# A change to a kernel

A Trainium2 kernel in raw Bass. Each change is traced through the code before it is run; then its result is given, and at the end why.

## The inputs

From the reference program:

~~~python
D_MODEL = 1024
BATCH = 1
SEQ = 512
DEPTH = 1
GRID_W = 64
HEAD_DIM = 64
ATTN_HEADS = 8
ATTN_KV_HEADS = 2
ATTN_GROUP = ATTN_HEADS // ATTN_KV_HEADS
ROPE_THETA = 10000.0
Q_BLOCK = 128
HGRN_HEADS = 8
HGRN_KEY_DIM = 64
HGRN_VAL_DIM = 64
HGRN_CHUNK = 32
ATTN_WIDTH = ATTN_HEADS * HEAD_DIM
KV_WIDTH = ATTN_KV_HEADS * HEAD_DIM
HGRN_KW = HGRN_HEADS * HGRN_KEY_DIM
HGRN_VW = HGRN_HEADS * HGRN_VAL_DIM
D_FF = 2816
NORM_EPS = 1e-6
IN_SPLITS = (ATTN_WIDTH, KV_WIDTH, KV_WIDTH, HGRN_KW, HGRN_KW, HGRN_KW, HGRN_VW, HGRN_VW, D_MODEL, D_MODEL)
IN_WIDTH = 3 * KV_WIDTH + ATTN_WIDTH - KV_WIDTH + 3 * HGRN_KW + 2 * HGRN_VW + 2 * D_MODEL
kernel_name = "hybrid_gqa_axial_hgrn2_macaron"
_drawn_inputs = setup_inputs
def setup_inputs(seed: int = 0) -> dict:
    key = jax.random.key(seed)
    ks = jax.random.split(key, 20)
    f32 = jnp.float32
    def w(k, shape, fan_in):
        return jax.random.normal(k, shape, f32) * (fan_in ** -0.5)
    def gain(k, shape):
        return 1.0 + 0.02 * jax.random.normal(k, shape, f32)
    return {
        "x": jax.random.normal(ks[0], (BATCH, SEQ, D_MODEL), f32),
        "ffn1_norm_g": gain(ks[1], (DEPTH, D_MODEL)),
        "ffn1_w_gate": w(ks[2], (DEPTH, D_MODEL, D_FF), D_MODEL),
        "ffn1_w_up": w(ks[3], (DEPTH, D_MODEL, D_FF), D_MODEL),
        "ffn1_w_down": w(ks[4], (DEPTH, D_FF, D_MODEL), D_FF),
        "mix_norm_g": gain(ks[5], (DEPTH, D_MODEL)),
        "w_in": w(ks[6], (DEPTH, D_MODEL, IN_WIDTH), D_MODEL),
        "q_norm_g": gain(ks[7], (DEPTH, HEAD_DIM)),
        "k_norm_g": gain(ks[8], (DEPTH, HEAD_DIM)),
        "hgrn_lb_logits": 0.1 * jax.random.normal(ks[9], (2, DEPTH + 1, HGRN_KW), f32),
        "hgrn_out_norm_g": gain(ks[10], (DEPTH, HGRN_VW)),
        "w_branch_attn": w(ks[11], (DEPTH, ATTN_WIDTH, D_MODEL), ATTN_WIDTH),
        "w_branch_hgrn": w(ks[12], (DEPTH, HGRN_VW, D_MODEL), HGRN_VW),
        "w_out": w(ks[13], (DEPTH, D_MODEL, D_MODEL), D_MODEL),
        "ffn2_norm_g": gain(ks[14], (DEPTH, D_MODEL)),
        "ffn2_w_gate": w(ks[15], (DEPTH, D_MODEL, D_FF), D_MODEL),
        "ffn2_w_up": w(ks[16], (DEPTH, D_MODEL, D_FF), D_MODEL),
        "ffn2_w_down": w(ks[17], (DEPTH, D_FF, D_MODEL), D_FF),
        "final_norm_g": gain(ks[18], (D_MODEL,)),
    }
def setup_inputs(seed=0):
    import zlib
    import numpy as np
    out = dict(_drawn_inputs(seed))
    spreads = {}
    factors = {'ffn1_norm_g': 5.869,
     'mix_norm_g': 5.759,
     'q_norm_g': 8.0,
     'k_norm_g': 8.0,
     'hgrn_lb_logits': 8.0,
     'hgrn_out_norm_g': 8.0,
     'ffn2_norm_g': 7.548,
     'final_norm_g': 2.91}
    for name, (base, spread) in spreads.items():
        noise = np.random.default_rng([zlib.crc32(name.encode()), seed]).standard_normal(out[name].shape)
        drawn = base * np.exp(spread * noise) if base else spread * noise
        out[name] = __import__('jax').numpy.asarray(drawn.astype(out[name].dtype))
    for name, factor in factors.items():
        out[name] = (out[name] * factor).astype(out[name].dtype)
    return out
~~~

## The kernel

This version passes the check below. Parts that the changes do not touch are left out, as marked.

~~~python
from contextlib import ExitStack
import numpy as np
import concourse.bass as bass
from concourse import mybir
F32 = mybir.dt.float32
F32R = mybir.dt.float32r
I32 = mybir.dt.int32
U32 = mybir.dt.uint32
ALU = mybir.AluOpType
ACT = mybir.ActivationFunctionType
AX = mybir.AxisListType
P = 128
D, S, FF = 1024, 512, 2816
HD = 64
NH, NKV = 8, 2
HH = 8
CHUNK = 32
SUPER = 2 * CHUNK
NSUP = S // SUPER
EPS = 1e-6
ROOT_D = D ** -0.5
KT = D // P
FT = FF // P
ST = S // P
# ... lines 25 to 27 left out
PAIRS = HH // 2
# ... lines 29 to 40 left out
V_TILES = {i: w for w, i in enumerate(i for i, (kind, _) in enumerate(PROJ) if kind in ("av", "hi"))}
# ... lines 42 to 46 left out
TILES = 2 * PAIRS
SCRATCH = 2048
ITEMS = 4 * ST
MIX_CONSTS = [("cos", S), ("sin", S), ("keep", S), ("mask", 2 * P), ("head_mean", P)]
MIX_COLS = sum(w for _, w in MIX_CONSTS)
def build(nc, xT_in, up1, down1, proj, gates, branch, wout, up2, down2, mix_const, small_const, gains, gain_row, lb_logits, x_spill, out):
    with ExitStack() as ctx:
        def sb(name, shape, dt=F32):
            return ctx.enter_context(nc.sbuf_tensor(name, shape, dt))
        def sem(name):
            return ctx.enter_context(nc.semaphore(name))
        small = sb("small", [P, 2 * P])
        ones, ident = small[:, 0:P], small[:, P:2 * P]
        gain = sb("gain", [P, 40])
        fac = sb("fac", [P, 2, NSUP, 2])
        gq8 = sb("gq8", [P, 1])
        lbl = sb("lbl", [P, 2, HH])
        lb, one_minus_lb, lb_minus_one = (sb(n, [P, HH]) for n in ("lb", "one_minus_lb", "lb_minus_one"))
        lbt = sb("lbt", [P, 2, HH])
        neg_max, prob_sum = sb("neg_max", [P, ITEMS, 2]), sb("prob_sum", [P, ITEMS, 2])
        inv_sum = sb("inv_sum", [P, ITEMS, 2])
        tok_sum = sb("tok_sum", [P, ST, 2])
        tok_b, tok_v, tok_y, tok_t = (sb(n, [P, ST]) for n in ("tok_b", "tok_v", "tok_y", "tok_t"))
# ... lines 70 to 75 stand in the diff
        w_hi, w_lo = sb("w_hi", [P, W_SLOTS, DW], F32R), sb("w_lo", [P, W_SLOTS, DW], F32R)
        rs = sb("rs", [P, S])
        sq_sum = sb("sq_sum", [P, S])
        sq = sb("sq", [P, S])
        REGION = 110 * 1024
        region_at = nc.sbuf_base
        sb("region", [P, REGION // 4])
        assert big_at % LINE == 0 and region_at % LINE == 0
        ffn_words = 2 * FT * S
        def at(name, kib, shape, dt=F32):
            n = 4 * int(np.prod(shape[1:]))
            assert kib * 1024 + n <= REGION, name
            return nc.alloc_sbuf_tensor_at(name, shape, dt, offset=region_at + int(kib * 1024))
        assert ffn_words * 4 <= 88 * 1024
        g_hi, g_lo = at("g_hi", 0, [P, FT, S], F32R), at("g_lo", 44, [P, FT, S], F32R)
        rs_t = at("rs_t", 94, [P, S])
        gn, sg, un = at("gn", 88, [P, S]), at("sg", 90, [P, S]), at("un", 92, [P, S])
        x_tok = at("x_tok", 94, [P, ST, D])
        out_gain = xT[:, 0:2, :].rearrange("p a b -> p (a b)")
        forget = at("forget", 0, [P, HH, S])
        yb = at("yb", 0, [P, 2 * PAIRS, S], F32R)
        ya_hi, ya_lo = at("ya_hi", 16, [P, 4, S], F32R), at("ya_lo", 24, [P, 4, S], F32R)
        hq, hgate = at("hq", 32, [P, 4, S]), at("hgate", 40, [P, 4, S])
        v_h = at("v_h", 48, [P, ST, S])
        consts = at("consts", 56, [P, MIX_COLS])
        c = {}
        col = 0
        for name, width in MIX_CONSTS:
            c[name] = consts[:, col:col + width]
            col += width
# ... lines 106 to 112 stand in the diff
        q_sq, q_ms, q_rs, q_t = (at(n, 87 + 2 * i, [P, S]) for i, n in enumerate(("q_sq", "q_ms", "q_rs", "q_t")))
        silu_tmp = [q_sq, q_ms, q_rs, q_t]
        k_in = [at("k_in0", 64, [P, S]), sq_sum]
        b_cum = [at("b_cum0", 66, [P, S]), at("b_cum1", 68, [P, S])]
        q_pad = [at("q_pad0", 78, [P, 7, S])[:, 0:7:6, :], xT[:, 6:8, :]]
        k_sc = [at("k_sc0", 70, [P, S]), at("k_sc1", 72, [P, S])]
        q_sc, k_end = at("q_sc", 74, [P, S]), at("k_end", 76, [P, S])
        k_nat = [at("k_nat0", 80, [P, ST, P]), at("k_nat1", 88, [P, ST, P])]
        kq_far = at("kq_far", 82, [P, NSUP, 2, CHUNK])
        state = [at("state0", 84, [P, HD, NSUP]), at("state1", 86, [P, HD, NSUP])]
        sc_m = [at("sc_m0", 96, [P, 2, S]), at("sc_m1", 100, [P, 2, S])]
        decay = [at("decay0", 104, [P, S])[:], at("decay1", 106, [P, S])[:]]
        spare = at("spare", 108, [P, 1, S])
        o_ms, o_rs = at("o_ms", 92, [P, S]), at("o_rs", 94, [P, S])
        o_t = at("o_t", 56, [P, S])
        o_u = at("o_u", 58, [P, S])
        m_hi, m_lo = at("m_hi", 66, [P, KT, S], F32R), at("m_lo", 48, [P, KT, S], F32R)
        places = {"x": xT, "hq": hq, "hgate": hgate, "spare": spare, "k_in0": k_in[0][:].unsqueeze(1),
                  "k_in1": k_in[1][:].unsqueeze(1)}
        gate_at = [places[name][:, n, :] for name, n in GATE_PLACES]
        ps = ctx.enter_context(nc.psum_tensor("ps", [P, 8, S], F32))
        UP_BANKS, RES_BANKS, MEAN_BANK, Y_BANKS = (0, 2), 4, 6, (6, 7)
        XT_BANKS, TOK_BANKS = (4, 5, 7), (4, 0)
# ... lines 136 to 140 left out
        hh_done, h_done, mean_done = sem("hh_done"), sem("h_done"), sem("mean_done")
# ... lines 142 to 152 left out
        s_done, nm_done, p_done, pt_done = sem("s_done"), sem("nm_done"), sem("p_done"), sem("pt_done")
        pta_done, ptb_done, pv_done = sem("pta_done"), sem("ptb_done"), sem("pv_done")
# ... lines 155 to 157 left out
        d1_done, d3_done = sem("d1_done"), sem("d3_done")
        fd_done, fac_done, kfar_done, qfar_done = sem("fd_done"), sem("fac_done"), sem("kfar_done"), sem("qfar_done")
        e5_done = sem("e5_done")
        e1_done, e2_done, e3_done, e4_done = sem("e1_done"), sem("e2_done"), sem("e3_done"), sem("e4_done")
# ... lines 162 to 165 left out
        ocp_done, pad_zeroed = sem("ocp_done"), sem("pad_zeroed")
# ... lines 167 to 169 left out
        spilled, x_back, sgate_done = sem("spilled"), sem("x_back"), sem("sgate_done")
# ... lines 171 to 180 left out
        head_rows = (slice(0, HD), slice(HD, P))
# ... lines 182 to 184 left out
        def _(sp):
            def x_part(n):
                sp.dma_start(xT[:, n, :], xT_in[:, n, :]).then_inc(x_loaded[n], 16)
            def weight_part(i, h):
                part = slice(PART * h, PART * (h + 1))
# ... lines 190 to 225 left out
            for t in range(ST):
                if t < ST - 1:
# ... lines 228 to 231 left out
            sp.wait_ge(out_stored, 16 * 2 * ST)
        @block.gpsimd
        def _(pool):
# ... lines 235 to 256 left out
            def to_end(u):
# ... lines 258 to 262 left out
                nc.gpsimd.tensor_tensor(fac[:, u % 2, :, :], upper, lower, ALU.subtract).then_inc(fd_done, 1)
                if u == 0:
                    pool.wait_ge(pt_done, 2 * ITEMS)
                else:
                    pool.wait_ge(kt_done, u)
                end = b3[:, :, 0 if u % 2 else SUPER - 1]
                nc.gpsimd.tensor_tensor(supers(k_end[:]), end.unsqueeze(2).to_broadcast([P, NSUP, SUPER]), b3,
                                        ALU.subtract).then_inc(d3_done, 1)
            def query(u):
                pool.wait_ge(e1_done, u + 1)
                pool.wait_ge(sil_done, u // 2 + 1)
                nc.gpsimd.tensor_tensor(q_sc[:], q_sc[:], hq[:, u // 2, :], ALU.mult).then_inc(qs_done, 1)
                pool.wait_ge(qs_done, u + 1)
                pool.wait_ge(fac_done, u + 1)
                late = 1 - u % 2
                nc.gpsimd.tensor_tensor(kq_far[:, :, late, :], supers(q_sc[:])[:, :, CHUNK * late:CHUNK * (late + 1)],
                                        fac[:, u % 2, :, late].unsqueeze(2).to_broadcast([P, NSUP, CHUNK]), ALU.mult).then_inc(qfar_done, 1)
            def key_to_end(u):
                pool.wait_ge(e3_done, u + 1)
                pool.wait_ge(k_done, u + 1)
                nc.gpsimd.tensor_tensor(k_end[:], k_end[:], k_in[u % 2][:], ALU.mult).then_inc(ke_done, 1)
            def gate_outputs(t):
# ... lines 285 to 292 stand in the diff
            to_end(0)
# ... lines 294 to 302 stand in the diff
                key_to_end(u + 1)
                if u and u % 2 == 0:
                    gate_outputs(u // 2 - 1)
                if u + 2 < TILES:
                    to_end(u + 2)
            gate_outputs(PAIRS - 1)
            pool.wait_ge(mean_done, 2)
            for n in range(KT):
                accumulate(n == 0, 16 + n)
            pool.wait_ge(grow_loaded, 16)
            for t in range(ST):
                pool.wait_ge(tsq_done, t + 1)
                nc.gpsimd.tensor_tensor(x_tok[:, t, 0:S], x_tok[:, t, 0:S], out_gain[:, 0:S], ALU.mult).then_inc(tgain_done, 1)
        @block.scalar
        def _(act):
            A = nc.scalar.activation
            for i in range(FIRST_UNITS):
                act.dma_start(raw[:, i, 0:PART], up1[i, :, 0:PART]).then_inc(part_loaded[0][i], 16)
            nc.scalar.preload_act_table_set("natural_log_exp_and_others")
            act.dma_start(xT[:, 1, :], xT_in[:, 1, :]).then_inc(x_loaded[1], 16)
            act.dma_start(raw[:, 0, PART:2 * PART], up1[0, :, PART:2 * PART]).then_inc(part_loaded[1][0], 16)
# ... lines 324 to 326 left out
            def split_hi(cst, it=0, width=None):
# ... lines 328 to 333 left out
                A(w_hi[:, cst % 4, 0:width], raw[:, cst % 2, 0:width], ACT.Copy).then_inc(hi_done, 1)
            def x_tile(r, it, q, split):
# ... lines 336 to 340 left out
                if split:
                    A(h_hi[:, n, :], xT[:, n, :], ACT.Copy,
                      scale=gain[:, bass.ds(8 * r + n, 1)]).then_inc(hh_done, 1)
            def x_to_tokens(groups):
                for g in groups:
                    act.wait_ge(xt_done, g + 1)
                    A(x_tok[:, g // 2, S * (g % 2):S * (g % 2 + 1)], ps[:, XT_BANKS[g % 3], :], ACT.Copy).then_inc(xtok_done, 1)
            def down_tokens():
# ... lines 349 to 352 left out
                for t in range(ST):
                    act.wait_ge(res_done, t + 1)
                    A(xT[:, 2 + t, :], x_tok[:, t, 0:S], ACT.Square, scale=ROOT_D, accum_out=tok_sum[:, t, 0:1]).then_inc(tsq_done, 1)
                    for u in range(FT // 2 + 3 * t, min(FT, FT // 2 + 3 * t + 3)):
                        split_hi(base + u + AHEAD)
                for t in range(ST):
                    act.wait_ge(res_done, ST + t + 1)
                    A((xT[:, 6, :], xT[:, 7, :], sq[:], sq_sum[:])[t], x_tok[:, t, S:D], ACT.Square, scale=ROOT_D,
# ... lines 361 to 363 left out
                    act.wait_ge(tsq_done, ST + t + 1)
                    A(tok_y[:, t:t + 1], tok_sum[:, t, 1:2], ACT.Ln, bias=tok_b[:, t:t + 1]).then_inc(tln_done, 1)
                    act.wait_ge(tln_done, t + 1)
                    A(tok_y[:, t:t + 1], tok_y[:, t:t + 1], ACT.Exp, scale=-0.5).then_inc(ty_done, 1)
                    act.wait_ge(trs_done, t + 1)
                    act.wait_ge(tgain_done, t + 1)
                    A(x_tok[:, t, 0:S], x_tok[:, t, 0:S], ACT.Copy, scale=tok_y[:, t:t + 1]).then_inc(out_act, 1)
                act.wait_ge(out_act, ST)
                act.dma_start(out[ST - 1, :, 0:S], x_tok[:, ST - 1, 0:S]).then_inc(out_stored, 16)
            def rms_estimate(m):
                act.wait_ge(mean_done, m + 1)
                A(sq[:], ps[:, MEAN_BANK, :], ACT.Copy, scale=1.0 / D, bias=EPS).then_inc(rv_done, 1)
# ... lines 376 to 378 left out
                A(rs[:], rs[:], ACT.Exp, scale=-0.5).then_inc(ry_done, 1)
            def ffn(k):
                base, f0 = BASE[f"up{k}"], FT * (k - 1)
                def up_body(it, first=False, groups=()):
                    for q in range(2):
# ... lines 384 to 394 left out
                        A(g_hi[:, 2 * it + q, :], un[:], ACT.Copy).then_inc(ghi_done, 1)
# ... lines 396 to 417 left out
                with act.Fori(0, KT // 2 - 1) as it:
                    down_body(it)
                down_body(KT // 2 - 1)
            def first_parts(h):
                part = slice(PART * h, PART * (h + 1))
                for i in range(FIRST_UNITS):
                    act.wait_ge(raw_loaded[i] if h == PARTS - 1 else part_loaded[h][i], 16)
                    A(w_hi[:, i, part], raw[:, i, part], ACT.Copy).then_inc(first_hi, 1)
            first_parts(0)
            act.wait_ge(const_loaded, 16)
            for n in range(KT):
                act.wait_ge(x_loaded[n], 16)
                A(h_hi[:, n, :], xT[:, n, :], ACT.Copy, scale=gain[:, n:n + 1]).then_inc(hh_done, 1)
                if n in PART_BEHIND:
                    first_parts(PART_BEHIND.index(n) + 1)
            for n in range(KT):
                if n >= 3:
                    act.wait_ge(sum_done, n - 1)
                A((sq, un)[n % 2][:] if n else sq_sum[:], xT[:, n, :], ACT.Square).then_inc(sq_done, 1)
                if n == 2:
                    split_hi(2)
# ... lines 439 to 447 stand in the diff
                    if q:
                        act.wait_ge(pt_done, 2 * q - 1 + a)
                    A(prob[:, a, :], ps[:, 2 + a, :], ACT.Exp, bias=neg_max[:, q, a:a + 1],
                      accum_out=prob_sum[:, q, a:a + 1]).then_inc(p_done, 1)
            def normalize_probs(q):
                act.wait_ge(inv_done, q + 1)
# ... lines 454 to 460 stand in the diff
                for j in range(HH):
                    A(forget[:, j, :], forget[:, j, :], ACT.Sigmoid).then_inc(fs_done, 1)
                    if j >= 4:
                        act.wait_ge(sil_done, j - 3)
                    A(silu_tmp[j % 4][:], (hq, hgate)[j // 4][:, j % 4, :], ACT.Sigmoid).then_inc(sl_done, 1)
                nc.scalar.preload_act_table_set("natural_log_exp_and_others")
            act.dma_start(consts[:], mix_const).then_inc(mix_loaded, 16)
            act.wait_ge(h_done, 16)
            act.dma_start(x_spill, xT[:]).then_inc(spilled, 16)
            nc.scalar.preload_act_table_set("natural_log_exp_and_others")
            base = BASE["proj"]
            for i, (kind, t) in enumerate(PROJ):
                if i == 2:
                    act.wait_ge(lb_ready, 1)
                    A(lbt[:], lbt[:], ACT.Exp).then_inc(lb_exp, 1)
                if 3 <= i <= 7:
                    m = i - 3
                    act.wait_ge(qms_done, m + 1)
                    if m:
                        act.wait_ge(qn_done, m)
                    A(q_ms[:], ps[:, 4, :], ACT.Copy, bias=EPS).then_inc(qeps_done, 1)
# ... lines 482 to 484 left out
                    A(q_rs[:], q_rs[:], ACT.Exp, scale=-0.5).then_inc(qr_done, 1)
                if 0 <= i - FIRST_ITEM - 1 < ITEMS:
# ... lines 487 to 498 left out
                if w is not None:
                    act.wait_ge(vt_done, w + 1)
                    vt = ps[:, 7, :].rearrange("p (a b) -> p a b", b=P)
                    A(v_a[:] if w == 0 else v_h[:, :, P * (w - 1):P * w], vt, ACT.Copy).then_inc(vn_done, 1)
                q = i - FIRST_ITEM
                if q >= 6 and q % 4 == 2:
                    y_hi(q // 4 - 1)
                if q >= 1:
                    prob_t_copy(q - 1)
                if 0 <= q < ITEMS:
                    exp_scores(q)
            gate_base = BASE["gates"]
            def log_f(u):
                if u >= 2:
                    act.wait_ge(ks_done, u - 1)
                    act.wait_ge(ke_done, u - 1)
                else:
                    act.wait_ge(s_done, 2 * ITEMS)
                act.wait_ge(fs_done, u + 1)
                A(k_in[u % 2][:], forget[:, u, :], ACT.Identity, bias=one_minus_lb[:, u:u + 1],
                  scale=lb_minus_one[:, u:u + 1]).then_inc(k_done, 1)
                A(forget[:, u, :], forget[:, u, :], ACT.Ln, bias=lb[:, u:u + 1], scale=one_minus_lb[:, u:u + 1]).then_inc(lf_done, 1)
# ... lines 521 to 544 stand in the diff
                act.wait_ge(oms_done, t + 1)
                A(o_ms[:], ps[:, 6, :], ACT.Copy, bias=EPS).then_inc(oeps_done, 1)
                act.wait_ge(oeps_done, t + 1)
                A(o_rs[:], o_ms[:], ACT.Ln).then_inc(act_seq, 1)
                act.wait_ge(act_seq, 5 + t + 1)
                A(o_rs[:], o_rs[:], ACT.Exp, scale=-0.5).then_inc(or_done, 1)
                act.wait_ge(or_done, t + 1)
                A(o_u[:], o_rs[:], ACT.Square).then_inc(oy_done, 1)
            def yb_hi(t):
                act.wait_ge(on_done, t + 1)
                A(yb[:, 2 * t, :], o_u[:], ACT.Copy).then_inc(ybhi_done, 1)
            def keys_to_sbuf(u):
                act.wait_ge(kt_done, u + 1)
                if u:
                    act.wait_ge(con_done, u)
                else:
                    act.wait_ge(zero_done, 6)
                for b, tokens in enumerate(head_rows):
                    A(k_nat[b][tokens, :, :].rearrange("p j c -> p (j c)"), ps[tokens, 6, :], ACT.Copy).then_inc(kn_done, 1)
            def outputs_to_sbuf(t):
                act.wait_ge(o_done, 2 * t + 2)
                if t:
                    act.wait_ge(on_done, t)
                for a, rows in enumerate(head_rows):
                    out = o_t[rows, :].rearrange("p (j b c) -> p j b c", b=2, c=P)
                    for b, from_rows in enumerate(head_rows):
                        A(out[:, :, b, :], ps[from_rows, 7, 2 * P * a:2 * P * (a + 1)].rearrange("p (j c) -> p j c", c=P),
                          ACT.Copy).then_inc(ocp_done, 1)
# ... lines 573 to 604 left out
            norm_exp(PAIRS - 1)
            yb_hi(PAIRS - 1)
            split_hi(gate_base + GATES_LAST[1] + AHEAD)
            base = BASE["branch"]
            for n in range(KT):
# ... lines 610 to 615 left out
                A(m_hi[:, n, :], gate_at[2 * n], ACT.Copy).then_inc(mhi_done, 1)
                if n == 4:
                    act.wait_ge(mlo_done, 4)
                    act.wait_ge(spilled, 16)
# ... lines 620 to 631 left out
        def _(dve):
            V = nc.vector
            seq = [0]
            def link(ins):
                seq[0] += 1
                ins.then_inc(dve_seq, 1)
                dve.wait_ge(dve_seq, seq[0])
            def tt(out, a, b, op):
                return V.tensor_tensor(out, a, b, op)
            def stt(out, a, s, b, op0, op1):
                return V.scalar_tensor_tensor(out, a, s, b, op0, op1)
# ... lines 643 to 669 left out
            def token_residual(t, half):
                out = x_tok[:, t, S * half:S * (half + 1)]
                stt(out, ps[:, TOK_BANKS[half] + t, :], 0.5, out, ALU.mult, ALU.add).then_inc(res_done, 1)
            def down_tokens():
# ... lines 674 to 676 left out
                dve.wait_ge(xtok_done, 2 * ST)
                dve.wait_ge(unit_done, base + half_units + W_CREDIT)
                for t in range(ST):
# ... lines 680 to 683 left out
                dve.wait_ge(tsq_done, ST)
                V.tensor_scalar(tok_b[:], tok_sum[:, :, 0], EPS, None, ALU.add).then_inc(tv_done, 1)
# ... lines 686 to 689 left out
                for t in range(ST):
                    col = slice(t, t + 1)
# ... lines 692 to 695 left out
                    dve.wait_ge(tsq_done, ST + t + 1)
                    link(V.tensor_scalar(tok_v[:, col], tok_sum[:, t, 1:2], tok_b[:, col], -0.5, ALU.add, ALU.mult))
# ... lines 698 to 700 left out
                finish(ST - 1)
# ... lines 702 to 745 left out
            def first_parts(h):
                part = slice(PART * h, PART * (h + 1))
# ... lines 748 to 750 left out
            def first_sum(n):
                dve.wait_ge(sq_done, n + 1)
                dve.wait_ge(sum_done, n)
                tt(sq_sum[:], sq_sum[:], (sq, un)[n % 2][:], ALU.add).then_inc(sum_done, 1)
            first_parts(0)
            for n in range(KT):
                h_tile(0, 0, n)
                if n in PART_BEHIND:
                    first_parts(PART_BEHIND.index(n) + 1)
            dve.wait_ge(sq_done, 1)
            dve.sem_inc(sum_done, 1)
            first_sum(1)
            split_lo(2)
            for n in range(2, KT):
                first_sum(n)
            ffn(1)
            def y_lo(t):
                dve.wait_ge(yahi_done, t + 1)
                tt(ya_lo[:, t, :], ps[:, Y_BANKS[t % 2], :], ya_hi[:, t, :].bitcast(F32), ALU.subtract).then_inc(yalo_done, 1)
            def inverse_sums(q):
                dve.wait_ge(p_done, 2 * q + 2)
                V.reciprocal(inv_sum[:, q, :], prob_sum[:, q, :]).then_inc(inv_done, 1)
# ... lines 773 to 779 stand in the diff
                        V.reduce_max(neg_max[:, q, a:a + 1], ps[:, 2 + a, :], AX.X, negate=True).then_inc(nm_done, 1)
            def lower_bound():
                dve.wait_ge(lb_loaded, 16)
                link(tt(lb[:], lbl[:, 0, :], lbl[:, 1, :], ALU.max))
                tt(lbt[:, 0, :], lbl[:, 0, :], lb[:], ALU.subtract)
                tt(lbt[:, 1, :], lbl[:, 1, :], lb[:], ALU.subtract).then_inc(lb_ready, 1)
                V.tensor_scalar(gq8[:], gain[:, 32:33], HD ** -0.5, None, ALU.mult)
                dve.wait_ge(lb_exp, 1)
                link(tt(lb[:], lbt[:, 0, :], lbt[:, 1, :], ALU.add))
                link(V.reciprocal(lb[:], lb[:]))
                link(tt(lb[:], lb[:], lbt[:, 0, :], ALU.mult))
                link(V.tensor_scalar(one_minus_lb[:], lb[:], -1.0, 1.0, ALU.mult, ALU.add))
                link(V.tensor_scalar(lb_minus_one[:], lb[:], -1.0, None, ALU.add))
            def silu(j):
                dve.wait_ge(sl_done, j + 1)
                if j < 4:
                    tt(hq[:, j, :], hq[:, j, :], silu_tmp[j][:], ALU.mult).then_inc(sil_done, 1)
                else:
                    stt(hgate[:, j - 4, :], hgate[:, j - 4, :], gain[:, 30 + j:31 + j], silu_tmp[j - 4][:],
                        ALU.mult, ALU.mult).then_inc(sil_done, 1)
            base = BASE["proj"]
            for i, (kind, t) in enumerate(PROJ):
# ... lines 802 to 810 left out
                if 0 <= i - FIRST_ITEM - 1 < ITEMS:
# ... lines 812 to 838 left out
            def gate_evac(g):
                if g == 0:
                    dve.wait_ge(spilled, 16)
# ... lines 842 to 845 left out
            def cumulate(u):
                b, turn = b_cum[u % 2], slice(None, None, -1 if u % 2 else 1)
                dve.wait_ge(lf_done, u + 1)
                V.tensor_tensor_scan(b[:, turn], c["keep"], forget[:, u, turn], 0.0, ALU.mult, ALU.add).then_inc(b_done, 1)
                dve.wait_ge(b_done, u + 1)
                b3 = chunks(b[:])
                mid = b3[:, :, CHUNK // 2 if u % 2 else CHUNK // 2 - 1]
                tt(chunks(k_sc[u % 2][:]), b3, mid.unsqueeze(2).to_broadcast([P, 2 * NSUP, CHUNK]), ALU.subtract).then_inc(d1_done, 1)
            def normalize(t):
                dve.wait_ge(oy_done, t + 1)
                link(stt(o_u[:], o_u[:], -0.5, o_ms[:], ALU.mult, ALU.mult))
                link(stt(o_rs[:], o_u[:], 1.5, o_rs[:], ALU.add, ALU.mult))
                dve.wait_ge(og_done, t + 1)
                tt(o_u[:], o_t[:], o_rs[:], ALU.mult).then_inc(on_done, 1)
                dve.wait_ge(on_done, t + 1)
            def yb_lo(t):
                dve.wait_ge(ybhi_done, t + 1)
                tt(yb[:, 2 * t + 1, :], o_u[:], yb[:, 2 * t, :].bitcast(F32), ALU.subtract).then_inc(yblo_done, 1)
                dve.wait_ge(yblo_done, t + 1)
            def query_key(u):
                par = u % 2
                dve.wait_ge(e2_done, u + 1)
                dve.wait_ge(k_done, u + 1)
                tt(k_sc[par][:], k_sc[par][:], k_in[par][:], ALU.mult).then_inc(ks_done, 1)
                dve.wait_ge(ks_done, u + 1)
                dve.wait_ge(fac_done, u + 1)
                tt(kq_far[:, :, par, :], supers(k_sc[par][:])[:, :, CHUNK * par:CHUNK * (par + 1)],
# ... lines 873 to 880 stand in the diff
                    tt(q_pad[u % 2][rows, a, :], b_cum[u % 2][rows, :], hq[rows, u // 2, :], ALU.mult).then_inc(qe_done, 1)
            def mask_scores(u):
                dve.wait_ge(sc_done, u + 1)
                if u >= 2:
                    dve.wait_ge(o_done, u - 1)
                d = u % 2
                V.copy_predicated(sc_m[d][:].rearrange("p a (j b) -> p (a j) b", b=P),
                                  c["mask"][:, P * d:P * (d + 1)].bitcast(U32).unsqueeze(1).to_broadcast([P, 2 * ST, P]),
                                  ps[:, 2:4, :].rearrange("p a (j b) -> p (a j) b", b=P)).then_inc(scm_done, 1)
            def scan_states(u):
                dve.wait_ge(con_done, u + 1)
                dve.wait_ge(e5_done, u + 1)
                if u >= 2:
                    dve.wait_ge(o_done, u - 1)
                turn = slice(None, None, -1 if u % 2 else 1)
                con, flat = ps[:, 4 + u % 2, :], state[u % 2][:].rearrange("p e n -> p (e n)")
                V.tensor_tensor_scan(flat[:, turn], decay[u % 2][:, turn], con[:, turn], 0.0, ALU.mult, ALU.add).then_inc(state_done, 1)
            g0, g1 = GATES_ATTN
            dve.wait_ge(s_done, 2 * ITEMS)
            gate_evac(g0)
            for j in range(HH):
# ... lines 902 to 940 left out
            normalize(PAIRS - 1)
            yb_lo(PAIRS - 1)
# ... lines 943 to 967 left out
        def _(pe):
            T = nc.tensor
            def product(bank, slot, tiles, moving_hi, moving_lo, first_wait=None, start=True, stop=True, off=0):
                for j in range(tiles):
                    if first_wait:
                        first_wait(j)
                    cols = slice(P * (off + j), P * (off + j + 1))
                    T.matmul(ps[:, bank, :], w_hi[:, slot, cols], moving_hi(j), start=start and j == 0, stop=False)
                    T.matmul(ps[:, bank, :], w_hi[:, slot, cols], moving_lo(j), start=False, stop=False)
                    ins = T.matmul(ps[:, bank, :], w_lo[:, slot, cols], moving_hi(j), start=False,
                                   stop=stop and j == tiles - 1)
                return ins
# ... lines 980 to 983 left out
            def mean(m):
# ... lines 985 to 987 left out
                T.matmul(ps[:, MEAN_BANK, :], ones, sq_sum[:], start=True, stop=True).then_inc(mean_done, 1)
            def x_transposes(g):
                t, half = g // 2, g % 2
                if g >= 3:
                    pe.wait_ge(xtok_done, g - 2)
                for i in range(4):
                    ins = T.transpose(ps[:, XT_BANKS[g % 3], P * i:P * (i + 1)], xT[:, 4 * half + i, P * t:P * (t + 1)], ident)
                ins.then_inc(xt_done, 1)
            def token_products(t, half, slot, kp, last=False):
                rows = slice(P * t, P * (t + 1))
                for i in range(2):
                    j, bank = 2 * kp + i, TOK_BANKS[half] + t
                    cols = slice(S * i, S * (i + 1))
                    first, end = kp == 0 and i == 0, kp == FT // 2 - 1 and i == 1
                    T.matmul(ps[:, bank, :], g_hi[:, j, rows], w_hi[:, slot, cols], start=first, stop=False)
                    T.matmul(ps[:, bank, :], g_lo[:, j, rows], w_hi[:, slot, cols], start=False, stop=False)
                    ins = T.matmul(ps[:, bank, :], g_hi[:, j, rows], w_lo[:, slot, cols], start=False, stop=end)
                return ins
            def down_tokens():
                base, half_units = BASE["down2"], FT // 2
                pe.wait_ge(xtok_done, 2 * ST)
                for half in range(2):
                    if half:
                        pe.wait_ge(gate_read, 2 * FT + BANK_CREDIT)
                        pe.wait_ge(up_read, 2 * FT + BANK_CREDIT)
                    for kp in range(half_units - (2 if half else 0)):
                        cst = base + half_units * half + kp
                        pe.wait_ge(lo_done, cst + 1 + RAW_CREDIT)
                        if half == 0:
                            pe.wait_ge(glo_done, FT + 2 * kp + 2)
                        for t in range(ST):
                            ins = token_products(t, half, cst % 4, kp)
                        ins.then_inc(unit_done, 1)
                cst = base + FT - 2
                pe.wait_ge(lo_done, cst + 2 + RAW_CREDIT)
                for t in range(ST):
                    token_products(t, 1, cst % 4, half_units - 2)
                    token_products(t, 1, (cst + 1) % 4, half_units - 1).then_inc(tok_done, 1)
            def first_pair():
                banks = UP_BANKS
                for j in range(KT):
                    cols = slice(P * j, P * (j + 1))
                    h, new = j // (KT // PARTS), j % (KT // PARTS) == 0
                    pe.wait_ge(hh_done, j + 1)
                    for i, bank in enumerate(banks):
                        if new:
                            pe.wait_ge(first_hi, FIRST_UNITS * h + i + 1)
                        T.matmul(ps[:, bank, :], w_hi[:, i, cols], h_hi[:, j, :], start=j == 0, stop=False)
                    pe.wait_ge(h_done, j + 1)
                    for i, bank in enumerate(banks):
                        T.matmul(ps[:, bank, :], w_hi[:, i, cols], h_lo[:, j, :], start=False, stop=False)
                    for i, bank in enumerate(banks):
                        if new:
                            pe.wait_ge(first_lo, FIRST_UNITS * h + i + 1)
                        ins = T.matmul(ps[:, bank, :], w_lo[:, i, cols], h_hi[:, j, :], start=False, stop=j == KT - 1)
                        if j == KT - 1:
                            ins.then_inc(unit_done, 1)
# ... lines 1045 to 1074 left out
                            cst = base + 2 * q + w
                            pe.wait_ge(lo_done, cst + 4 * it + 1 + RAW_CREDIT)
                            wait = (lambda j: pe.wait_ge(glo_done, f0 + FT // 2 * w + j + 1)) if first and q == 0 else None
                            product(RES_BANKS + q, cst % 4, FT // 2, lambda j: g_hi[:, FT // 2 * w + j, :],
                                    lambda j: g_lo[:, FT // 2 * w + j, :], wait, start=w == 0, stop=w == 1).then_inc(unit_done, 1)
                down_body(0, True)
                with pe.Fori(1, KT // 2) as it:
                    down_body(it)
            pe.wait_ge(warm_ready, 1)
            for _ in range(WARM):
                T.matmul(ps[:, WARM_BANK, :], g_lo[:, 0, 0:P], g_lo[:, 0, :], start=True, stop=True)
            ffn(1)
            base = BASE["proj"]
            def scores(q):
                t, qt = q // 4, q % 4
                if q == 0:
                    pe.wait_ge(rope_done, 5)
                for a in range(2):
                    if q:
                        pe.wait_ge(p_done, 2 * q - 1 + a)
                    rows = slice(HD * a, HD * (a + 1))
# ... lines 1096 to 1127 stand in the diff
                    scores(q)
            for i, (kind, t) in enumerate(PROJ):
                cst = base + i
                pe.wait_ge(lo_done, cst + 1 + RAW_CREDIT)
                pe.wait_ge(proj_read, i + 1)
                h_unit(i % 2, cst, h_wait(1) if i == 0 else None).then_inc(unit_done, 1)
                if i == 0:
                    mean(1)
                if i == 1:
                    pe.wait_ge(mix_loaded, 16)
                w = V_TILES.get(i - 1)
                if w is not None:
                    pe.wait_ge(proj_read, i + BANK_CREDIT)
                    if w:
                        pe.wait_ge(vn_done, w)
                    for j in range(ST):
                        ins = T.transpose(ps[:, 7, P * j:P * (j + 1)], v_tmp[:, P * j:P * (j + 1)], ident)
                    ins.then_inc(vt_done, 1)
                if 2 <= i <= 6:
                    m = i - 2
                    pe.wait_ge(qsq_done, m + 1)
                    if m:
                        pe.wait_ge(qeps_done, m)
                    T.matmul(ps[:, 4, :], c["head_mean"], q_sq[:], start=True, stop=True).then_inc(qms_done, 1)
# ... lines 1152 to 1166 left out
            for q, g in zip(range(len(PROJ) - FIRST_ITEM, ITEMS + 3), GATES_ATTN):
# ... lines 1168 to 1171 left out
            def mean_square(t):
                pe.wait_ge(osq_done, t + 1)
                pe.wait_ge(kn_done, 2 * min(2 * t + 3, TILES))
                T.matmul(ps[:, 6, :], c["head_mean"], o_ms[:], start=True, stop=True).then_inc(oms_done, 1)
            def key_transposes(u):
# ... lines 1177 to 1181 left out
                for j in range(ST):
                    ins = T.transpose(ps[:, 6, P * j:P * (j + 1)], k_end[:, P * j:P * (j + 1)], ident)
                ins.then_inc(kt_done, 1)
            def chunk_scores(u):
# ... lines 1186 to 1189 left out
                for j in range(ST):
                    cols = slice(P * j, P * (j + 1))
                    for a, rows in enumerate(head_rows):
                        T.matmul(ps[:, 2 + a, cols], k_sc[u % 2][rows, cols], q_sc[rows, cols], start=True, stop=True)
# ... lines 1194 to 1196 left out
                for n in range(NSUP):
                    s0 = SUPER * (n % 2) + CHUNK * early
                    cols = slice(SUPER * n + CHUNK * late, SUPER * n + CHUNK * (late + 1))
                    for a, rows in enumerate(head_rows):
                        ins = T.matmul(ps[s0:s0 + CHUNK, 2 + a, cols], kq_far[rows, n, early, :], kq_far[rows, n, late, :],
                                       start=True, stop=True)
                ins.then_inc(sc_done, 1)
            def contributions(u):
# ... lines 1205 to 1209 left out
                for n in range(NSUP):
                    j = n // 2
                    for a, rows in enumerate(head_rows):
                        h = u // 2 * 2 + a
                        ins = T.matmul(ps[rows, 4 + u % 2, :].rearrange("p (e n) -> p e n", n=NSUP)[:, :, n],
                                       k_nat[n % 2][:, j, HD * a:HD * (a + 1)], v_h[:, j, HD * h:HD * (h + 1)], start=True, stop=True)
                ins.then_inc(con_done, 1)
            def outputs(u):
# ... lines 1218 to 1223 left out
                for j0 in (0, 2):
                    for a in range(2):
                        h = 2 * t + a
                        for b, rows in enumerate(head_rows):
                            T.matmul(ps[rows, 7, 2 * P * a + HD * j0:2 * P * a + HD * j0 + P], v_h[:, j0 + b, HD * h:HD * (h + 1)],
                                     sc_m[d][:, a, P * (j0 + b):P * (j0 + b + 1)], start=d == 0 and j0 == 0 and a == 0, stop=False)
                    for i in range(2):
                        for b, rows in enumerate(head_rows):
# ... lines 1232 to 1234 left out
                            out = ps[rows, 7, :].rearrange("p (a j c) -> p a j c", a=2, c=SUPER)[:, :, j0 + i, :]
                            ins = T.matmul(out, state[d][:, :, n + 1 if d else n - 1], q_pad[d][:, :, SUPER * n:SUPER * (n + 1)],
                                           start=False, stop=d == 1 and n >= NSUP - 3)
                ins.then_inc(o_done, 1)
# ... lines 1239 to 1253 left out
            mean_square(PAIRS - 1)
# ... lines 1255 to 1278 left out
def kernel(**inputs):
# ... lines 1280 to 1297 left out
    at, start = {}, 0
    for name, width in (("aq", NH * HD), ("ak", P), ("av", P), ("hq", S), ("ff", S), ("fb", S), ("hi", S), ("hg", S),
                        ("ga", D), ("gb", D)):
        at[name] = start
        start += width
    head = np.arange(HD)
    def cols(kind, t):
        if kind == "aq":
            return at["aq"] + np.concatenate([HD * t + head, HD * (t + 4) + head])
        if kind == "hf":
            return at[("ff", "fb")[t % 2]] + block(t // 2)
        return at[kind] + block(t)
    w_in = a["w_in"][0]
    proj = square_units(w_in, [cols(kind, t) for kind, t in PROJ])
    pair_rows = np.concatenate([np.concatenate([HD * t + head, HD * (t + 4) + head]) for t in range(4)])
# ... lines 1313 to 1317 left out
    def column_tiles(v):
        return v.reshape(-1, P).T
# ... lines 1320 to 1323 left out
    lb = a["hgrn_lb_logits"].reshape(2, 2, PAIRS, 2, HD).transpose(3, 4, 1, 2, 0).reshape(P, 2, HH)
    grid_w, n_freq = 64, HD // 4
# ... lines 1326 to 1329 left out
    cos = np.cos(ang).astype(np.float32)[:, p % 32].T
    sin = np.sin(ang).astype(np.float32)[:, p % 32].T * np.where(p % HD < 32, -1.0, 1.0)[:, None]
# ... lines 1332 to 1334 left out
    head_mean = (p[:, None] // HD == p[None] // HD) / HD
    consts = np.concatenate([cos, sin, keep, mask, head_mean], axis=1).astype(np.float32)
    xT = a["x"][0].reshape(S, KT, P).transpose(2, 1, 0)
# ... lines 1338 to 1345 left out
    out = nc.dram_tensor("out_dram", (ST, P, D), F32, kind="ExternalOutput").ap()
# ... lines 1347 to 1350 left out
~~~

## The check

Each version is built for the chip and then run in the instruction-level simulator with its race detector on. The run must end, and the outputs must be finite and agree with the reference within bounds. A version can fail by a data race, a semaphore race, a deadlock, NaN or inf, wrong values, a read of memory that it has not written, or a refusal by the build. The simulator fills memory that was never written with NaN and refuses most reads of bytes that still belong to an earlier tile.

## Change 1, to the kernel above

~~~diff
--- before.py
+++ after.py
@@ -70,6 +70,7 @@
         pad_at = -(-nc.sbuf_base // 32) * 32
         big_at = -(-(pad_at + 32) // LINE) * LINE
         sb("to_line", [P, (big_at - pad_at) // 4])
+        assert nc.sbuf_base == big_at
         xT = sb("xT", [P, KT, S])
         h_hi, h_lo = sb("h_hi", [P, KT, S], F32R), sb("h_lo", [P, KT, S], F32R)
         raw = sb("raw", [P, RAW_SLOTS, DW])
@@ -106,7 +107,9 @@
         qk = at("qk", 64, [P, 5, S])
         v_a = at("v_a", 74, [P, ST, P])
         prob = at("prob", 76, [P, 2, S])
-        prob_t = at("prob_t", 80, [P, 2, ST, P])
+        prob_t0 = nc.alloc_sbuf_tensor_at("prob_t0", [P, ST, 4, P], F32, offset=big_at + 2 * 4 * S)
+        prob_t1 = [nc.alloc_sbuf_tensor_at("prob_t1a", [P, ST // 2, 4, P], F32, offset=big_at + 6 * 4 * S),
+                   at("prob_t1b", 56, [P, ST // 2, 4, P])]
         q_cos = prob
         q_swap = [at("q_swap0", 16, [P, S]), at("q_swap1", 18, [P, S])]
         v_tmp = at("v_tmp", 85, [P, S])
@@ -285,8 +288,6 @@
                 pool.wait_ge(osq_done, t + 1)
                 pool.wait_ge(sil_done, HH)
                 nc.gpsimd.tensor_tensor(o_t[:], o_t[:], hgate[:, t, :], ALU.mult).then_inc(og_done, 1)
-            pool.wait_ge(spilled, 16)
-            nc.gpsimd.memset(q_pad[1], 0.0).then_inc(pad_zeroed, 1)
             pool.wait_ge(sil_done, HH)
             pool.wait_ge(pt_done, 2 * ITEMS)
             nc.gpsimd.memset(q_pad[0], 0.0).then_inc(pad_zeroed, 1)
@@ -294,9 +295,11 @@
             query(0)
             key_to_end(0)
             pool.wait_ge(sil_done, HH)
-            pool.wait_ge(pv_done, ITEMS)
+            pool.wait_ge(pv_done, PAIRS)
             for masked in k_nat:
                 nc.gpsimd.memset(masked[:], 0.0).then_inc(zero_done, 1)
+            pool.wait_ge(spilled, 16)
+            nc.gpsimd.memset(q_pad[1], 0.0).then_inc(pad_zeroed, 1)
             to_end(1)
             for u in range(TILES - 1):
                 query(u + 1)
@@ -439,9 +442,11 @@
             ffn(1)
             def prob_t_copy(q):
                 act.wait_ge(pt_done, 2 * q + 1)
-                if q:
-                    act.wait_ge(pv_done, q)
-                A(prob_t[:, 0, :, :].rearrange("p a b -> p (a b)"), ps[:, 4, :], ACT.Copy).then_inc(pta_done, 1)
+                if q == 0:
+                    act.wait_ge(spilled, 16)
+                elif q % 4 == 0:
+                    act.wait_ge(pv_done, q // 4)
+                A(prob_t0[:, :, q % 4, :], ps[:, 4, :].rearrange("p (j c) -> p j c", c=P), ACT.Copy).then_inc(pta_done, 1)
             def exp_scores(q):
                 for a in range(2):
                     act.wait_ge(nm_done, 2 * q + 1 + a)
@@ -454,7 +459,7 @@
                 for a in range(2):
                     A(prob[:, a, :], prob[:, a, :], ACT.Copy, scale=inv_sum[:, q, a:a + 1]).then_inc(pn_done, 1)
             def y_hi(t):
-                act.wait_ge(pv_done, 4 * t + 4)
+                act.wait_ge(pv_done, t + 1)
                 A(ya_hi[:, t, :], ps[:, Y_BANKS[t % 2], :], ACT.Copy).then_inc(yahi_done, 1)
             def sigmoids():
                 act.wait_ge(proj_read, len(PROJ) + BANK_CREDIT)
@@ -521,24 +526,24 @@
             def exponentials(u):
                 act.wait_ge(d1_done, u + 1)
                 if u == 0:
-                    act.wait_ge(pv_done, ITEMS)
+                    act.wait_ge(pv_done, PAIRS)
                     act.wait_ge(zero_done, 4)
                 if u:
                     act.wait_ge(sc_done, u)
                 b, first, end = b_cum[u % 2], (1, 0)[u % 2], (SUPER - 1, 0)[u % 2]
                 A(q_sc[:], k_sc[u % 2][:], ACT.Exp).then_inc(e1_done, 1)
+                act.wait_ge(fd_done, u + 1)
+                A(fac[:, u % 2, :, :], fac[:, u % 2, :, :], ACT.Exp).then_inc(fac_done, 1)
+                act.wait_ge(e1_done, u + 1)
+                A(k_sc[u % 2][:], k_sc[u % 2][:], ACT.Exp, scale=-1.0).then_inc(e2_done, 1)
+                act.wait_ge(d3_done, u + 1)
+                A(k_end[:], k_end[:], ACT.Exp).then_inc(e3_done, 1)
                 if u >= 2:
                     act.wait_ge(state_done, u - 1)
-                act.wait_ge(fd_done, u + 1)
-                A(fac[:, u % 2, :, :], fac[:, u % 2, :, :], ACT.Exp).then_inc(fac_done, 1)
                 n = slice(first, first + NSUP - 1)
                 ends = b[:].rearrange("p (n c) -> p n c", c=SUPER)[:, n, end]
                 A(decay[u % 2].rearrange("p (e n) -> p e n", n=NSUP)[:, :, n],
                   ends.unsqueeze(1).to_broadcast([P, HD, NSUP - 1]), ACT.Exp).then_inc(e5_done, 1)
-                act.wait_ge(e1_done, u + 1)
-                A(k_sc[u % 2][:], k_sc[u % 2][:], ACT.Exp, scale=-1.0).then_inc(e2_done, 1)
-                act.wait_ge(d3_done, u + 1)
-                A(k_end[:], k_end[:], ACT.Exp).then_inc(e3_done, 1)
                 act.wait_ge(e5_done, u + 1)
                 A(b[:], b[:], ACT.Exp).then_inc(e4_done, 1)
             def norm_exp(t):
@@ -773,7 +778,11 @@
             def attention_step(q):
                 if 0 <= q - 1 < ITEMS:
                     dve.wait_ge(pt_done, 2 * q)
-                    V.tensor_copy(prob_t[:, 1, :, :].rearrange("p a b -> p (a b)"), ps[:, 5, :]).then_inc(ptb_done, 1)
+                    if q == 1:
+                        dve.wait_ge(spilled, 16)
+                    for half in range(2):
+                        V.tensor_copy(prob_t1[half][:, :, (q - 1) % 4, :],
+                                      ps[:, 5, S // 2 * half:S // 2 * (half + 1)].rearrange("p (j c) -> p j c", c=P)).then_inc(ptb_done, 1)
                 if 0 <= q < ITEMS:
                     for a in range(2):
                         dve.wait_ge(s_done, 2 * q + 1 + a)
@@ -873,8 +882,8 @@
                    fac[:, par, :, par].unsqueeze(2).to_broadcast([P, NSUP, CHUNK]), ALU.mult).then_inc(kfar_done, 1)
             def query_from_edge(u):
                 dve.wait_ge(e4_done, u + 1)
-                if u == 0:
-                    dve.wait_ge(pad_zeroed, 2)
+                if u < 2:
+                    dve.wait_ge(pad_zeroed, u + 1)
                 if u >= 2:
                     dve.wait_ge(o_done, u - 1)
                 for a, rows in enumerate(head_rows):
@@ -1096,32 +1105,33 @@
                     T.matmul(ps[:, 2 + a, :], qk[rows, 1 + t, P * qt:P * (qt + 1)], qk[rows, 0, :],
                              start=True, stop=True).then_inc(s_done, 1)
             def prob_transposes(q):
-                for a, ev in ((0, pta_done), (1, ptb_done)):
+                for a in range(2):
                     pe.wait_ge(pn_done, 2 * q + 1 + a)
-                    if q:
-                        pe.wait_ge(ev, q)
+                    if q and a == 0:
+                        pe.wait_ge(pta_done, q)
+                    if q and a == 1:
+                        pe.wait_ge(ptb_done, 2 * q)
                     for j in range(ST):
                         ins = T.transpose(ps[:, 4 + a, P * j:P * (j + 1)], prob[:, a, P * j:P * (j + 1)], ident)
                     ins.then_inc(pt_done, 1)
-            def weighted(q):
-                t, qt = q // 4, q % 4
-                if q == 0:
+            def weighted(t):
+                if t == 0:
                     pe.wait_ge(vn_done, 1)
-                if q == 4:
+                if t == 1:
                     pe.wait_ge(vn_done, 5)
-                if t >= 2 and qt == 0:
+                if t >= 2:
                     pe.wait_ge(yalo_done, t - 1)
-                pe.wait_ge(pta_done, q + 1)
-                pe.wait_ge(ptb_done, q + 1)
+                pe.wait_ge(pta_done, 4 * t + 4)
+                pe.wait_ge(ptb_done, 8 * t + 8)
                 for j in range(ST):
-                    for a in range(2):
-                        rows = slice(HD * a, HD * (a + 1))
-                        ins = T.matmul(ps[rows, Y_BANKS[t % 2], P * qt:P * (qt + 1)], v_a[:, j, rows], prob_t[:, a, j, :],
+                    for a, rows in enumerate(head_rows):
+                        probs = prob_t1[j // 2][:, j % 2, :, :] if a else prob_t0[:, j, :, :]
+                        ins = T.matmul(ps[rows, Y_BANKS[t % 2], :], v_a[:, j, rows], probs.rearrange("p s c -> p (s c)"),
                                        start=j == 0, stop=j == ST - 1)
                 ins.then_inc(pv_done, 1)
             def items(q):
-                if 0 <= q - 2 < ITEMS:
-                    weighted(q - 2)
+                if 0 <= q - 2 < ITEMS and q % 4 == 1:
+                    weighted((q - 2) // 4)
                 if 0 <= q - 1 < ITEMS:
                     prob_transposes(q - 1)
                 if 0 <= q < ITEMS:
~~~

### Trace

1. The hunks, in order.
 - Asserts `nc.sbuf_base == big_at` before `xT`.
 - Replaces `prob_t` (region 80 KiB) with `prob_t0` at `big_at`+4096, `prob_t1a` at `big_at`+12288 and `prob_t1b` at region 56 KiB.
 - Pool: moves the `q_pad[1]` memset behind the `k_nat` memsets, with its `spilled` wait; `pv_done` threshold 16 becomes 4.
 - ACT: `prob_t_copy` writes slot `q % 4`, with new `spilled` and `pv_done` waits; `y_hi` waits `t + 1`.
 - ACT `exponentials`: the `state_done` wait and e5 move behind e3.
 - DVE: the bank 5 copy is split in two, so `ptb_done` counts 2 per item.
 - DVE: `pad_zeroed` thresholds become 1 and 2.
 - PE: `weighted(t)` runs once per pair, 512 columns wide, at `q % 4 == 1`.

2. The assert. `big_at` is `pad_at` rounded up with at least 32 bytes of room, and `to_line` takes exactly `big_at - pad_at` bytes per partition. With 32-byte placement it starts at `pad_at` and ends at `big_at`. `LINE` is not printed, but both names already had to agree for `big_at % LINE == 0` to be a useful claim. Nothing printed contradicts the assert.

3. Bytes. `xT` is 8·2048 = 16384 bytes. `prob_t0` is 4·4·128·4 = 8192 bytes, over `xT` tiles 2 to 5. `prob_t1a` is 2·4·128·4 = 4096 bytes, tiles 6 and 7, ending at 16384. `prob_t1b` covers region 56 to 60 KiB. `consts` is 1920·4 = 7680 bytes from 56: cos 56-58, sin 58-60, keep 60-62, mask 62-63, head_mean 63-63.5. Only cos and sin are overwritten, so `cumulate` and `mask_scores` keep their constants.

4. Are cos and sin dead at the first write of `prob_t1b`? That write is DVE `attention_step(1)`, after `pt_done` 2. The transposes need `pn_done`, which needs the exp of `scores(0)`, which needs `rope_done` 5: all five q/k tiles are rotated. The rope lines are left out, but `q_cos = prob` already required those products to be consumed before exp writes `prob`. The next users of 56-60, `o_t` and `o_u`, follow `o_done` 2, a PE increment issued after `weighted(3)`.

5. Are the bytes of `xT` free? ACT waits `spilled` 16 at q = 0 and DVE waits it at its first copy. Sixteen is the full DMA count, which the Trainium skill's DMA page says means all data has landed. The spill was issued after `h_done` 16, so the h tiles have read `xT`. ACT's own reads of `xT` for the mean feed the `rs` that scales the projections ahead of `scores(0)`. The spill needs nothing from the attention part, so no cycle arises.

6. Do the gates collide? `gate_evac(g0)` runs on DVE after `s_done` 32, when `weighted(3)` may not have finished. `GATE_PLACES` and `GATES_ATTN` are left out. The new buffers leave tiles 0 and 1 free, room for exactly two early gates, but no printed line fixes that placement. Gates after these come from later PE products, and their completion follows `weighted(3)`. This remains the chief open point.

7. PE trips of `items`. `weighted` runs for q in 2..17 with q % 4 == 1: q = 5, 9, 13, 17, giving t = 0, 1, 2, 3.
 - q = 5: needs `pta_done` 4 and `ptb_done` 8. Transposes 0 to 3 were issued by q = 4; ACT `prob_t_copy(3)` and DVE `attention_step(4)` supply them without needing items(5).
 - q = 9: needs 8 and 16, plus `vn_done` 5. The old code needed that value at q = 6, so its producers are already placed earlier.
 - q = 13: `yalo_done` 1. `y_hi(0)` is at ACT q = 6 and waits `pv_done` 1, set at PE q = 5. The old threshold 4 was met at that same q = 5.
 - q = 17: 16 and 32, and `yalo_done` 2.
 `y_hi(1)` at ACT q = 10 needs `pv_done` 2, from PE q = 9. No cycle is found.

8. Reuse of slots. ACT `prob_t_copy(4)` rewrites slot 0, with `pv_done` 1 and `pt_done` 9. `weighted(0)` stands before `prob_transposes(4)` on PE, so both can be met. The DVE copy of item 4 carries no `pv_done` wait: is it a race? It waits `pt_done` 10. PE issues `weighted(0)` earlier, and the TensorE page says matmuls start and complete in program order. Hence the reads of slot 0 are over.

9. Banks 4 and 5. Transposes of item q into bank 4 wait `pta_done` q; into bank 5, `ptb_done` 2q, which is both half copies of items 0 to q-1. For q = 1 that is 2; for q = 15 it is 30. Before `contributions(1)` writes bank 5, `weighted(3)` has waited 32 on the same engine. Any unseen wait on the old smaller count would be met sooner, and this PE wait still orders the bank.

10. The matmul. Output is 64 partitions by 512 fp32, one whole bank; moving operand is [128, 512]; stationary is [128, 64]. In `prob_t0[:, j, :, :]`, s and c are contiguous, 512 elements. The copies are [P,4,128] on ACT and [P,2,128] per DVE half, with matching shapes on both sides. Each `start` at j = 0 clears its own two quadrants: rows 0-63 for a = 0, 64-127 for a = 1, so the interleaved groups do not disturb each other. Column 128·s + c equals the old `P * qt` placement.

11. `pad_zeroed`. Both increments are on Pool: `q_pad[0]` gives 1, `q_pad[1]` gives 2. DVE waits 1 for u = 0 and 2 for u = 1. The memset of `xT` tiles 6 and 7 follows `pv_done` 4, which covers the reads of `prob_t1a`. It needs e1, e3 and k of u = 0, none of which waits on a pad. `q_pad[0]` (78-80 and 90-92) keeps its waits on `pt_done` 32 and `sil_done` 8.

12. `pv_done` at 4 elsewhere. `q_sc` (74-76) lies over `v_a`, and e1 waits `pv_done` 4, the last product. `k_nat` and `kq_far` now only overlap dead bytes. An unseen wait for 16 would hang, but every printed one has been converted.

13. `exponentials`. e2 still waits e1, which read `k_sc`; fac waits `fd_done`; e3 waits `d3_done`. e4 overwrites `b` after d1, fd, d3 and e5, so all its readers are done. The `state_done` u-1 wait protects `decay[u % 2]` from scan u-2 and still stands directly before e5. fac, e2 and e3 touch neither decay nor state; moving a wait later on this queue cannot add a cycle, since no other engine needs e5 to produce what e2 or e3 waits for beyond the `fd_done` and `d3_done` already awaited.

14. Weighing. No printed line leads to a fault. The riskiest new access is the DVE write to a reused `prob_t1` slot, closed by `dve.wait_ge(pt_done, 2 * q)` together with PE order. The unseen gate placement and any unseen `pv_done` wait are the residual risks. The forecast is a pass.

Verdict before the run: it passes the check (chance of passing: 86 in 100).

### Result

The version passed the check. It also gave the right result on a Trainium2 chip.

## Why change 1 passed

A near version failed with a data race:

~~~text
RaceCondition: Single-core race (core 0)
WRITE(prob_t0_67) without proper synchronization with prior op READ(xT) that updates spilled to 16, but this WRITE only waited on spilled >= 0. The prior op is SDMA packets on HWDGE queue of Activation (qActDynamicHW) engines 0,1,2,3,4,5,6,7,8,9,10,11,12,13,14,15 (#6 on engine 0).
Prior Instruction I-889 : ACT DMACopy wait:S[h_done]>=16 out=[dt.float32@x_spill_dram_set:[[4096, 128], [1, 4096]]] in=[dt.float32@xT_set:[[4096, 128], [1, 4096]]] queue=qActDynamicHW mode=Copy oob_is_err=True cce_op=AluOpType.bypass single_packet=False ant_dge_precooked=True  update:S[spilled]+=16
[cut]
~~~

From that version to this one:

~~~diff
--- before.py
+++ after.py
@@ -443,5 +443,7 @@
             def prob_t_copy(q):
                 act.wait_ge(pt_done, 2 * q + 1)
-                if q >= 4 and q % 4 == 0:
+                if q == 0:
+                    act.wait_ge(spilled, 16)
+                elif q % 4 == 0:
                     act.wait_ge(pv_done, q // 4)
                 A(prob_t0[:, :, q % 4, :], ps[:, 4, :].rearrange("p (j c) -> p j c", c=P), ACT.Copy).then_inc(pta_done, 1)
@@ -777,4 +779,6 @@
                 if 0 <= q - 1 < ITEMS:
                     dve.wait_ge(pt_done, 2 * q)
+                    if q == 1:
+                        dve.wait_ge(spilled, 16)
                     for half in range(2):
                         V.tensor_copy(prob_t1[half][:, :, (q - 1) % 4, :],
~~~

`prob_t0` and `prob_t1a` now lie over `xT` tiles 2 to 7, which `act.dma_start(x_spill, xT[:]).then_inc(spilled, 16)` reads. The easiest break was a probability copy landing on those bytes while the spill was still reading them.

Without the waits, nothing in the near version ordered that copy after the spill. The message pairs WRITE(prob_t0_67) with the read of `xT` by I-889 and says that the write "only waited on spilled >= 0". Both belong to ACT, but the copy runs on ScalarE and the spill runs on the DMA engines, so issuing the DMA earlier from ACT does not show that it has finished. The message shows this case: it names the prior op as SDMA packets on the HWDGE queue of Activation and finds no wait on `spilled`. The Trainium skill's page on DMA adds that only the full 16 means all data has landed.

This version has `if q == 0: act.wait_ge(spilled, 16)` before the first ACT copy. ACT's later copies follow that wait on the same queue. `if q == 1: dve.wait_ge(spilled, 16)` guards the first DVE copy into `prob_t1`. The message does not name the DVE pair, so a race there is likely (not run with the ACT wait alone).

Slot reuse is closed separately. ACT waits `pv_done`, and DVE waits `pt_done`, whose transposes PE issues after the `weighted` call that read the slot.

The trace in hindsight. The forecast was right. Step 5 decided it: both first copies wait `spilled` 16, the full count. The near run confirms that the ACT wait is needed. Step 14 ranked the DVE slot reuse as riskiest; step 8 had closed it through PE order.

The pass settles for this build what rested on left-out lines: the assert of step 2, the rope reads of step 4, the gate placement of step 6 and any unseen `pv_done` wait of step 12. The chip's right result is separate evidence for the values.

To carry over. When a buffer is moved onto bytes that a DMA still reads, check that each engine's first write there waits, itself or through other engines' waits, for that DMA's full semaphore count, including on the engine that issued the DMA.
